# A change to a kernel

A Trainium2 kernel in raw Bass. Each change is traced through the code before it is run; then its result is given, and at the end why.

## The inputs

From the reference program:

~~~python
D_MODEL = 1024
BATCH = 1
SEQ = 256
DEPTH = 2
RET_HEAD_DIM = 128
RET_WIDTH = D_MODEL // 2
RET_HEADS = RET_WIDTH // RET_HEAD_DIM
HGRN_HEAD_DIM = 128
HGRN_WIDTH = D_MODEL - RET_WIDTH
HGRN_HEADS = HGRN_WIDTH // HGRN_HEAD_DIM
MIX_WIDTH = RET_WIDTH + HGRN_WIDTH
IN_WIDTHS = [RET_WIDTH] * 4 + [HGRN_WIDTH] * 5
IN_COLS = sum(IN_WIDTHS)
RET_CHUNK = 128
HGRN_CHUNK = 64
ROPE_BASE = 10000.0
N_EXPERTS = 16
CAPACITY_FACTOR = 2
EXPERT_FF = 1024
NORM_EPS = 1e-6
GRID_W = 64
CTX_LEN = 256
N_MIXERS = 2
N_POOL_GROUPS = 4
POOL_WINDOWS = (2, 4, 8, 16)
POOL_GROUP_DIM = D_MODEL // N_POOL_GROUPS
HEAD_DIM = 128
N_Q_HEADS = D_MODEL // HEAD_DIM
N_KV_HEADS = 2
Q_PER_KV = N_Q_HEADS // N_KV_HEADS
QKV_DIM = (N_Q_HEADS + 2 * N_KV_HEADS) * HEAD_DIM
ROPE_THETA = 10000.0
Q_BLOCK = 128
D_FF = 4 * D_MODEL
N_MOD = 6
EPS = 1e-6
N_POOL_LAYERS = (DEPTH + 1) // 2
N_ATTN_LAYERS = DEPTH // 2
_drawn_inputs = setup_inputs
def setup_inputs(seed=0):
    out = dict(first_inputs(seed))
    for name, value in second_inputs(seed + 1).items():
        if name != "x":
            out[name + "_2"] = value
    return out
def setup_inputs(seed=0):
    import zlib
    import numpy as np
    out = dict(_drawn_inputs(seed))
    spreads = {}
    factors = {'ret_norm_g': 3.622,
     'hgrn_norm_g': 3.33,
     'lower_bounds': 7.72,
     'norm2_g': 2.814,
     'final_norm_g': 2.946,
     'g_mix_pre_2': 3.313,
     'g_mlp_post_2': 2.847,
     'g_q_2': 8.0,
     'g_k_2': 8.0,
     'g_mix_post_2': 5.041,
     'pool_scale_2': 2.768}
    for name, (base, spread) in spreads.items():
        noise = np.random.default_rng([zlib.crc32(name.encode()), seed]).standard_normal(out[name].shape)
        drawn = base * np.exp(spread * noise) if base else spread * noise
        out[name] = __import__('jax').numpy.asarray(drawn.astype(out[name].dtype))
    for name, factor in factors.items():
        out[name] = (out[name] * factor).astype(out[name].dtype)
    return out
~~~

## The kernel

This version passes the check below. Parts that the changes do not touch are left out, as marked.

~~~python
import itertools
from contextlib import ExitStack
import numpy as np
import concourse.bass as bass
from concourse import mybir
ALU = mybir.AluOpType
ACT = mybir.ActivationFunctionType
F32 = mybir.dt.float32
F32R = mybir.dt.float32r
BF16 = mybir.dt.bfloat16
U8 = mybir.dt.uint8
U32 = mybir.dt.uint32
# ... lines 13 to 17 left out
NT = S // P
# ... lines 19 to 27 left out
NQ, NKV = 8, 2
# ... lines 29 to 34 left out
GRID_W = 64
SLOT = 4096
RING1 = 7
RING2 = 4
LATE = RING1 + 2
EARLY = RING1 + 3
LEVELS = (1, 2, 4, 8, 16, 32, 64)
COLS = {}
_n = 0
for _name, _w in (("norm1_g", 16), ("norm2_g", 16), ("ret_g", 8), ("hgrn_g", 8), ("lower", 8),
                  ("b_ada", 96), ("g_mix_pre", 16), ("g_mix_post", 16), ("g_mlp_pre", 16),
                  ("g_mlp_post", 16), ("c", 8), ("c_ctx", 8)):
    COLS[_name] = (_n, _n + _w)
    _n += _w
NCOLS = _n
CONSTS = {}
_n = 0
for _name, _w in (("ident", P), ("cos", NT * P), ("sin", NT * P), ("decay", H4 * 3 * P),
                  ("sel", 2), ("token", NT), ("delta", NEXP)):
    CONSTS[_name] = (_n, _n + _w)
    _n += _w
NCONST = _n
RQ, RK, RV, RG, HQ, HFF, HFB, HI, HG = range(9)
PROJECTIONS = (RQ, RK, HFF, HFB, HQ, RV, HI, RG, HG)
EARLY_AFTER = tuple((kind, t) for kind in (RV, HI, RG, HG) for t in range(2))
# ... lines 60 to 67 stand in the diff
SPREADS = ((0, 0, GROUP, 6), (0, GROUP, NEXP, 7), (1, 0, NEXP, 6))
CTX_UNITS = 8
CTX_MID = ({3: "pool", **{6 + n: n for n in range(8)}},
           {**{3 + n: 8 + n for n in range(8)}, 13: "kv"})
HIDDEN_BANKS = (0, 1, 6, 7)
X_ORDER = (0, 1, 2, 3, 6, 7, 4, 5)
SPLITS = len(PROJECTIONS) + 2
RV_ROWS, HI_ROWS, RG_ROWS, HG_ROWS, OUT_0, OUT_1 = range(SPLITS - 6, SPLITS)
def build_program(nc, x, cols, w_in, w_out, w_router, w_gate, w_up, w_down, final_g, ctx_x, w_ada,
                  w_pool, pool_scale, w_qkv, g_qk, w_o, w_mlp_in, w_mlp_out, consts, masks,
                  bands, rope2, saved, out):
    es = ExitStack()
    at = [640]
    here = {}
    def place(name, shape, dtype=F32, where=None):
        size = int(np.prod(shape[1:])) * (1 if dtype == U8 else 2 if dtype == BF16 else 4)
        offset = at[0] if where is None else here[where]
        here[name] = offset
        if where is None:
            at[0] += (size + 31) // 32 * 32
        return nc.alloc_sbuf_tensor_at(name, list(shape), dtype, offset=offset)
    ring = place("ring", [P, RING1, SLOT])
    ident_all = place("consts_sb", [P, NCONST])
    col = place("cols_sb", [P, NCOLS])
    mods = place("mods", [P, DEPTH, NMOD * KC, 2])
# ... lines 93 to 194 left out
    qst = place("q_stat", [P, 3, NT * NQ])
# ... lines 196 to 221 left out
    qT2 = place("qT2", [P, NQ, S])
# ... lines 223 to 225 left out
    oT = place("oT", [P, NQ, S], where="x_full")
# ... lines 227 to 242 left out
    landed = [S_(f"landed{i}") for i in range(RING1 + 4)]
# ... lines 244 to 253 left out
    items, free_at, count = {}, {}, [0, [0] * (RING1 + 4), [0] * (RING1 + 4)]
    def item(name, slot, dmas):
        count[1][slot] += 16 * dmas
        items[name] = (slot, count[0], count[1][slot])
        free_at[name] = count[2][slot]
        count[0] += 1
        count[2][slot] = count[0]
    rounded_free = []
    for layer in range(DEPTH):
        rounded_free.append(count[2][4:6])
        a, b, c, d = sorted(range(4), key=lambda slot: count[2][slot])
        early = iter(ADA_EARLY[layer])
        for n, kind in enumerate(PROJECTIONS):
            if (kind, 0) in EARLY_AFTER:
                item(("ada", *next(early)), d, 1)
            item(("mix", layer, n), (a, b, c, d, a, b, c, a, b)[n], 1)
            if (kind, 1) in EARLY_AFTER:
                item(("ada", *next(early)), d, 1)
        rounded = [4 + (SPLITS * layer + j) % 2 for j in (OUT_0, OUT_1)]
        own = RING1 - 1
        for n in range(2):
            item(("w_out", layer, n), (c, a)[n], 1)
            count[2][rounded[n]] = count[0]
        for piece, slot in zip(ADA_REST[layer], (b, d)):
            item(("ada", *piece), slot, 1)
        slots = itertools.chain((rounded[0], c, RING1, RING1 + 1, own, EARLY, a, b, d, rounded[1],
                                 LATE),
                                itertools.cycle((c, rounded[0], own, a, b, d, rounded[1])))
        for e in range(NEXP):
            for n in (0, 2):
                for part, slot in enumerate(sorted(itertools.islice(slots, 2))):
                    item(("moe", layer, e, n + part), slot, 2 if (e, n) == (0, 0) else 1)
            for n in (4, 5):
                item(("moe", layer, e, n), next(slots), 1)
            if e in CTX_MID[layer]:
                item(("ctx", CTX_MID[layer][e]), next(slots), 1)
    def block2_first(layer):
        return [("mix2", 0, 0)] if layer == 0 else [("mix2", 1, n) for n in (2, 0, 1, 3, 4)]
    order2 = sorted(range(RING2), key=lambda slot: count[2][slot])
    assert count[2][order2[1]] < count[0] - 1 and count[2][order2[2]] < count[0]
# ... lines 294 to 300 stand in the diff
            item(last_pieces[3], next(ring2), 1)
        for n in range(16):
            item(("mlp", layer, n), next(ring2), 1)
    def wait_landed(pe, name):
        slot, _, value = items[name]
        pe.wait_ge(landed[slot], value)
        return slot_of(slot)
    def slot_of(slot):
        if slot in (LATE, EARLY):
            return (late, early_late)[slot - LATE][:, :]
        return ring[:, slot, :] if slot < RING1 else extra[:, slot - RING1, :]
    def pair_of(low, high):
        assert high < LATE
        return ring[:, low:high + 1:high - low, :] if low < RING1 else extra[:, :, :]
    filled, frees, where_is, read_by = [0] * 8, [0] * 8, {}, {}
    def take(pe, name, bank, readers=1):
        if frees[bank]:
            pe.wait_ge(bank_free[bank], frees[bank])
        frees[bank] += readers
        read_by[name] = (bank_free[bank], frees[bank])
        where_is[name] = (bank, None, None)
        return psum[bank]
    def fill(ins, name):
        bank = where_is[name][0]
        filled[bank] += 1
# ... lines 326 to 334 left out
    def freed(eng, name):
        eng.wait_ge(*read_by[name])
# ... lines 337 to 383 left out
    def _(pe):
# ... lines 385 to 408 left out
        def product(ps, left, right, first, last):
# ... lines 410 to 412 left out
            return mm(ps, ll, rh, start=False, stop=last, skip_group_check=True)
        def ada_item(piece, bank):
            tag = ("ada", *piece)
            w = wait_landed(pe, tag).rearrange("p (c n) -> p c n", c=KC)
            if piece == (0, 0):
                pe.wait_ge(S_("silu_c_ready"), 2)
            ps = take(pe, ("row", *piece), bank)
            for k in range(2):
                for g in range(4):
                    ins = mm(ps[32 * g:32 * g + 32, :], cT[:, 2 * g + k, :], w[:, 2 * g + k, :],
                             start=k == 0, stop=k == 1)
            fill_and_release(ins, ("row", *piece), tag)
# ... lines 425 to 437 left out
        for l in range(DEPTH):
# ... lines 439 to 574 left out
            def early_ada():
# ... lines 576 to 578 left out
                ada_item(ADA_EARLY[l][k], 6)
                early_done[0] += 1
            def rest_ada(k):
                ada_item(ADA_REST[l][k], 2)
            def rest_columns(k):
                ada_columns(("rest", l), ADA_REST[l], k, 3)
            for n, kind in enumerate(PROJECTIONS):
# ... lines 586 to 628 left out
            def logits(t):
                for b in range(2):
                    freed(pe, ("x2", l, t, b))
                name = ("logit", l, t)
                ps = take(pe, name, 4 + t)
                pe.wait_ge(S_("router_landed"), 16 * (l + 1))
                for c in range(KC):
                    ins = mm(ps[:, 0:NEXP], xT[:, c, t * P:(t + 1) * P], wr[:, c, :],
                             start=c == 0, stop=c == KC - 1)
                fill(ins, name)
            amid = {3: lambda: turn_rows(0), 7: lambda: logits(0)}
            first, second = range(KC // 2), range(KC // 2, KC)
            names = [("w_out", l, 0, t) for t in range(NT)]
            out_0 = len(PROJECTIONS)
            rows_times(take(pe, names[0], 0), 0, out_0, 1, chunks=first)
            turn_mixed(1, lambda t: freed(pe, ("hgrn_o", l, t)))
            rows_times(take(pe, names[1], 1), 1, out_0, None, chunks=first)
            fill(rows_times(psum[0], 0, out_0, 1, chunks=second), names[0])
            fill_and_release(rows_times(psum[1], 1, out_0, None, chunks=second), names[1],
                             ("w_out", l, 0))
            for t in range(NT):
                name = ("w_out", l, 1, t)
                ins = rows_times(take(pe, name, t), t, out_0 + 1, None, amid if t else {})
                if t == NT - 1:
                    fill_and_release(ins, name, ("w_out", l, 1))
# ... lines 654 to 670 stand in the diff
                what, first, end, bank = SPREADS[part]
                ps = take(pe, name, bank)
                ins = mm(ps[:, first * CAP:end * CAP], ones[0:NEXP, :],
                         spread[:, what, first:end, :].rearrange("e a b -> e (a b)"),
                         start=True, stop=True)
                fill(ins, name)
            def gather(g, half):
                if (g, half) == (0, 0):
                    for t in range(NT):
                        xs_ready(t)
                    freed(pe, ("spread", l, 0))
                elif (g, half) == (1, 0):
                    freed(pe, ("spread", l, 1))
                name = ("xe", l, g, half)
                ps = take(pe, name, 4 + half)
                for k in range(4):
                    c = 4 * half + k
                    for t in range(NT):
                        ins = mm(ps[:, k * ROWS:(k + 1) * ROWS], xs[:, t, c * P:(c + 1) * P],
                                 onehot[:, t, g * ROWS:(g + 1) * ROWS], start=t == 0,
                                 stop=t == NT - 1)
                fill(ins, name)
            def turn_gates(g, half):
                if (g, half) == (0, 0):
# ... lines 695 to 744 left out
            def down(e):
# ... lines 746 to 748 left out
                if i == 0:
                    banks = [take(pe, name, half) for half, name in enumerate(names)]
# ... lines 751 to 1015 left out
        def last_columns(k, bank, rows_=ada_s):
            ada_columns(("last", k), ADA_LAST[k:k + 1], 0, bank, rows_)
        ada_item(ADA_LAST[0], 2)
# ... lines 1019 to 1033 left out
        last_columns(0, 3)
# ... lines 1035 to 1055 left out
        def project(t, n, name, bank, it, last):
# ... lines 1057 to 1061 left out
            if last:
# ... lines 1063 to 1081 left out
                    ins = turn(ps[:, at_:at_ + P], kv[:, t, 0, g * P:(g + 1) * P], ident)
            fill(ins, "kT")
        ada_item(ADA_LAST[1], 1)
        turn_tile(0)
        last_columns(1, 1)
        pe.wait_ge(S_("out_added"), out_done[1] + 8)
        post_rows("rows_mix1", 4)
        for t in range(NT):
            for b in range(2):
                freed(pe, ("xa", t, b))
            project(t, 2, ("kv", t), 6 + t, ("mix2", 1, 2), t == NT - 1)
            project(t, 0, ("q", 0, t), 2 + t, ("mix2", 1, 0), t == NT - 1)
            if t == 0:
                turn_tile(1)
            else:
                turn_keys()
            project(t, 1, ("q", 1, t), 4 + t, ("mix2", 1, 1), t == NT - 1)
        def turn_queries(pair, bank):
            pe.wait_ge(S_("q_rot_ready"), 3 + pair // 2)
            name = ("qT", pair)
            ps = take(pe, name, bank)
            for head in (2 * pair, 2 * pair + 1):
                for t in range(NT):
                    at_ = (head % 2) * S + t * P
                    ins = turn(ps[:, at_:at_ + P], qr[:, t, head * P:(head + 1) * P], ident)
# ... lines 1107 to 1112 stand in the diff
        def scores(u):
            head, t = divmod(u, NT)
            name = ("s", u)
            ps = take(pe, name, (0, 1, 6, 7)[u % 4])
            ins = mm(ps[:, :], qT2[:, head, t * P:(t + 1) * P], kT2[:, head // 4, :],
                     start=True, stop=True)
            fill(ins, name)
        def turn_probs(u):
            name = ("pT", u)
            pe.wait_ge(S_("prob_ready"), u + 1)
            ps = take(pe, name, 2 + u % 2)
            for j in range(4):
                ins = turn(ps[:, j * P:(j + 1) * P], pr[:, u % 2, j * P:(j + 1) * P], ident)
            fill(ins, name)
        def values(head):
            name = ("o", head)
            freed(pe, ("pT", 2 * head))
            freed(pe, ("pT", 2 * head + 1))
            ps = take(pe, name, 4 + head % 2)
            g = head // 4
            for j in range(4):
                left = (kv[:, j, 1, g * P:(g + 1) * P] if j < NT
                        else cv[:, j - NT, g * P:(g + 1) * P])
                ins = mm(ps[:, 0:S], left, prT[:, j, :], start=j == 0, stop=j == 3)
            fill(ins, name)
        scores(0)
        scores(1)
        for u in range(NQ * NT):
            if u == 1:
                for pair in (2, 3):
                    turn_queries(pair, 2 + pair)
            if u + 2 == NQ:
                for pair in (2, 3):
# ... lines 1146 to 1154 stand in the diff
        for t in range(NT):
            for n in range(2):
                it = ("mix2", 1, 3 + n)
                w = wait_landed(pe, it).rearrange("p (c n) -> p c n", c=KC)
                name = ("wo", n, t)
                ps = take(pe, name, 6 - 2 * t + n, readers=2)
                for c in range(KC):
                    if c >= NQ - 2:
                        freed(pe, ("o", c))
                    ins = mm(ps[:, :], oT[:, c, t * P:(t + 1) * P], w[:, c, :], start=c == 0,
                             stop=c == KC - 1)
                if t == NT - 1:
                    fill_and_release(ins, name, it)
                else:
                    fill(ins, name)
            if t == 0:
                post_rows("rows_mlp1", 2)
        ada_item(ADA_LAST[2], 0)
        ada_item(ADA_LAST[3], 1)
        last_columns(2, 2)
        transposes("xm1", lambda t: xs2[:, t, :], xs2_ready, first=4)
        last_columns(3, 3, ada_t)
        mlp(1)
    @block.scalar
    def _(act):
# ... lines 1180 to 1234 left out
        def exp_and_silu():
            expect("lower_shifted")
            f(lb[:, 2, :, :], lb[:, 2, :, :], ACT.Exp).then_inc(S_("lower_exp"), 1)
            for i, name in enumerate(("c", "c_ctx")):
                f(cT[:, :, i], C(name), ACT.Silu).then_inc(S_("silu_c_ready"), 1)
        def ada_row(piece, rows_=ada_s):
            name = ("row", *piece)
            ps = full(act, name)
            free(f(rows_[:, :], ps[:, :], ACT.Copy), name)
# ... lines 1244 to 1251 left out
        for l in range(DEPTH):
# ... lines 1253 to 1270 left out
            for d, kind in enumerate((HFF, HFB)):
# ... lines 1272 to 1311 left out
            for kind in PROJECTIONS:
                if kind in where:
                    for t in range(NT):
# ... lines 1315 to 1329 left out
                        if (kind, t) in EARLY_AFTER:
                            ada_row(next(early))
# ... lines 1332 to 1340 left out
                return C("ret_g", H4 * l + c) if c < H4 else C("hgrn_g", H4 * l + c - H4)
            high_chunks(("mix", l), mix_gain, (0, 1))
            for t in range(NT):
                name = ("hgrn_o", l, t)
                ps = full(act, name)
                step(f(kdec[:, t, 0:2, :].rearrange("p a n -> p (a n)"), ps[:, :],
                       ACT.Square, accum_out=ssq[:, t:t + 1]))
                f(std[:, t:t + 1], ssq[:, t:t + 1], ACT.Sqrt, bias=eps[:, :],
                  scale=1.0 / W4).then_inc(S_("std_ready"), 1)
            high_item(l, OUT_1)
            high_chunks(("mix", l), mix_gain, (2, 3))
            def out_ready(t):
                for n in range(2):
                    freed(act, ("w_out", l, n, t))
            def odd_rows(t):
                name = ("x2", l, t, 1)
                ps = full(act, name)
                for c in range(4):
                    ins = f(xT[:, 4 + c, t * P:(t + 1) * P], ps[:, c * P:(c + 1) * P], ACT.Identity,
                            scale=C("norm2_g", KC * l + 4 + c))
                    if c < 3:
                        step(ins)
                free(ins, name)
            for t in range(NT):
                norm_stats(1, lambda _, t=t: out_ready(t), lambda _, t=t: h[:, t, :],
# ... lines 1366 to 1379 stand in the diff
                           accum_out=ssq[:, 2 + t:3 + t]))
                f(std[:, 2:4], ssq[:, 2:4], ACT.Sqrt, bias=eps[:, :],
                  scale=1.0 / D).then_inc(S_("std_ready"), 1)
            def ctx_odd(tag, l2, which):
                odd_chunks(tag, lambda c: cxT[:, c, :],
                           lambda c: mod_gain[:, l2, which, 1, c:c + 1],
                           lambda c: mods[:, l2, 3 * which * KC + c, 1:2])
            def ctx_row(i):
                for half in range(2):
                    name = ("crow", i, half)
                    ps = full(act, name)
                    free(f(crow[:, half * 512:(half + 1) * 512], ps[:, :], ACT.Copy), name)
            def ctx_step(e):
                if (l, e) == (0, 2):
                    act.wait_ge(S_("ctx_landed"), 16)
                    ctx_stats(cx)
                elif (l, e) == (0, 3):
                    odd_chunks("cpool_d", lambda c: cdiffT[:, c, :],
                               lambda c: mod_gain[:, 0, 0, 1, c:c + 1])
                    for half in range(2):
                        name = ("cscale", half)
                        ps = full(act, name)
                        free(f(crow[:, half * 512:(half + 1) * 512], ps[:, :], ACT.Copy), name)
                elif (l, e) == (0, 4):
                    for t in range(NT):
# ... lines 1405 to 1492 left out
        def bank_stats(t, names):
            for half, name in enumerate(names):
# ... lines 1495 to 1524 left out
        def mlp(l):
# ... lines 1526 to 1535 left out
            def blocks(i, last):
                for n in range(4):
                    plan = hidden_plan if n < 2 else output_plan
                    for unit in range(4):
                        if not (last and n == 3):
# ... lines 1541 to 1560 left out
        ada_row(ADA_LAST[0])
# ... lines 1562 to 1574 left out
        ada_row(ADA_LAST[1])
# ... lines 1576 to 1578 left out
        for t in range(NT):
            name = ("kv", t)
            ps = full(act, name)
            step(f(kv[:, t, :, :], ps[:, :].rearrange("p (a b) -> p a b", a=2), ACT.Copy))
            free(f(xs2[:, t, 0:2 * P], ps[:, 0:2 * P], ACT.Square), name)
            expect("k_sum2_ready")
            heads = slice(t * NKV, (t + 1) * NKV)
            f(kst[:, 1, heads], kst[:, 0, heads], ACT.Sqrt, bias=eps[:, :],
              scale=1.0 / P).then_inc(S_("k_std_ready"), 1)
            for n in range(2):
                name = ("q", n, t)
                ps = full(act, name)
                part = slice(n * 512, (n + 1) * 512)
                f(q_sq[:, t, part], ps[:, :], ACT.Square).then_inc(S_("q_sq_ready"), 1)
                free(f(q_raw[:, t, part], ps[:, :], ACT.Copy), name)
                expect("q_sum_ready")
                heads = slice(t * NQ + 4 * n, t * NQ + 4 * n + 4)
                f(qst[:, 1, heads], qst[:, 0, heads], ACT.Sqrt, bias=eps[:, :],
                  scale=1.0 / P).then_inc(S_("q_std_ready"), 1)
                if (n, t) == (0, 0):
                    odd_modulated(1)
        def query_copies(pair):
            name = ("qT", pair)
            ps = full(act, name)
            free(f(qT2[:, 2 * pair:2 * pair + 2, :], ps[:, :].rearrange("p (a t) -> p a t", a=2),
# ... lines 1604 to 1609 stand in the diff
            ps = full(act, name)
            free(f(pr[:, u % 2, :], ps[:, :], ACT.Exp, bias=soft[:, u % 4, 1:2],
                   scale=HEAD_SCALE, accum_out=soft[:, u % 4, 2:3]), name)
        exponentials(0)
        for u in range(NQ * NT):
            if u + 1 < NQ * NT:
                exponentials(u + 1)
            if u == 1:
                for pair in (2, 3):
                    query_copies(pair)
            name = ("pT", u)
            ps = full(act, name)
# ... lines 1622 to 1627 stand in the diff
            if t:
                ada_row(ADA_LAST[2])
            pre_norm(t, 1)
            if t == 0:
                row_of("rows_mlp1", 0, 1)
        ada_row(ADA_LAST[3], ada_t)
        high_modulated("xm1", 1, lambda b: freed(act, ("last", 2 + b // 2)))
        mlp(1)
        for t in range(NT):
            post_norm(t, 1)
    @block.vector
    def _(dve):
        turn = InTurn(dve, "dve_step")
        tick, step, free = turn.tick, turn.tick, turn.free
        v = nc.vector
        tt, ts, stt = turn(v.tensor_tensor), turn(v.tensor_scalar), turn(v.scalar_tensor_tensor)
        copy, reciprocal, reduce = turn(v.tensor_copy), turn(v.reciprocal), turn(v.tensor_reduce)
        memset, top8, top8_at = turn(v.memset), turn(v.max), turn(v.max_index)
        replace, copy_where = turn(v.match_replace), turn(v.copy_predicated)
        seen = {}
        def expect(name, k=1):
            seen[name] = seen.get(name, 0) + k
            dve.wait_ge(S_(name), seen[name])
        def normalise(tiles, src, out, signal, first=0):
# ... lines 1652 to 1673 left out
        def split_chunks(tag, gain, after=lambda b: None, banks=range(4)):
# ... lines 1675 to 1686 left out
        def ada_bias(tag, batch):
            ps = full(dve, tag)
            runs = []
            for k, (layer, n) in enumerate(batch):
                if runs and runs[-1][0] == layer and runs[-1][1] + runs[-1][3] == n:
                    runs[-1][3] += 1
                else:
                    runs.append([layer, n, k, 1])
            for layer, n, k, some in runs:
                ins = tt(mods[:, layer, 4 * n:4 * (n + some), :],
                         ps[:, 8 * k:8 * (k + some)].rearrange("p (a b) -> p a b", b=2),
                         C("b_ada", NMOD * KC * layer + 4 * n, 4 * some).unsqueeze(2)
                         .broadcast_to([P, 4 * some, 2]), ALU.add)
                if k + some < len(batch):
                    tick(ins)
            free(ins, tag)
        def gains(layer, which, pre):
            at_ = (3 * which + 1) * KC
            for s in range(2):
                tick(stt(mod_gain[:, layer, which, s, :], mods[:, layer, at_:at_ + KC, s], 1.0,
                         C(pre, KC * layer, KC), ALU.add, ALU.mult))
# ... lines 1708 to 1729 left out
        for l in range(DEPTH):
# ... lines 1731 to 1748 left out
            for i, kind in enumerate((RQ, RK)):
# ... lines 1750 to 1823 left out
            for kind in PROJECTIONS[5:]:
# ... lines 1825 to 1829 left out
                if kind == HG:
# ... lines 1831 to 1846 left out
                    ada_bias(("early", l), ADA_EARLY[l])
# ... lines 1848 to 1935 left out
                name = ("xe", l, g, half)
                ps = full(dve, name)
                part = slice(4 * half, 4 * half + 4)
                free(tt(xeT[:, g % 2, part, :], ps[:, :].rearrange("p (c s) -> p c s", c=4),
                        gain2[:, part, :], ALU.mult), name)
            for half in range(2):
                gathered(0, half)
            def gates_of():
                freed(dve, ("spread", l, 1))
                name = ("spread", l, 2)
                ps = full(dve, name)
                for t in range(NT):
                    marks = onehot[:, t, :].rearrange("p (g i s) -> p g i s", g=NGROUP, i=GROUP)
                    gates = ps[:, :].rearrange("p (g i s) -> p g i s", g=NGROUP, i=GROUP)
                    tick(tt(gated[:, t, :, 0:GROUP, :], marks, gates, ALU.mult))
                    ins = tt(gated[:, t, :, GROUP:, :], marks[:, :, 0:GROUP - 1, :],
                             gates[:, :, 0:GROUP - 1, :], ALU.mult)
                    if t == 0:
                        tick(ins)
                free(ins, name)
            def add_sums(g, t):
                for half in range(2):
                    name = ("sum", l, g, t, half)
                    ps = full(dve, name)
# ... lines 1960 to 1967 stand in the diff
                          first=2)
            def ctx_even(tag, l2, which):
                even_chunks(tag, lambda c: cxT[:, c, :],
                            lambda c: mod_gain[:, l2, which, 1, c:c + 1],
                            lambda c: mods[:, l2, 3 * which * KC + c, 1:2])
            def ctx_add(i):
                freed(dve, ("crow", i, 0))
                freed(dve, ("crow", i, 1))
                expect("std_ready")
                step(reciprocal(rinv[:, 2:4], std[:, 2:4]))
                for t in range(NT):
                    tick(stt(cy[:, t, :], cy[:, t, :], rinv[:, 2 + t:3 + t], crow[:, :],
                             ALU.mult, ALU.mult))
                    tt(cx[:, t, :], cx[:, t, :], cy[:, t, :],
                       ALU.add).then_inc(S_("ctx_x_ready"), 1)
            def ctx_step(e):
                if (l, e) in ((0, 2), (0, 5), (1, 2), (1, 12)):
                    ctx_normalise()
                elif (l, e) == (0, 3):
                    even_chunks("cpool_d", lambda c: cdiffT[:, c, :],
                                lambda c: mod_gain[:, 0, 0, 1, c:c + 1])
                elif (l, e) in ((0, 6), (1, 3)):
                    ctx_even(("cxm", l), 0, 1)
                elif (l, e) == (1, 13):
# ... lines 1992 to 2084 left out
        def last_bias(k):
            ada_bias(("last", k), ADA_LAST[k:k + 1])
# ... lines 2087 to 2091 left out
        def gate_banks(t, names, tag):
            for half, name in enumerate(names):
# ... lines 2094 to 2131 left out
        def mlp(l, tag):
# ... lines 2133 to 2163 left out
            def blocks(i, last):
                for n in range(4):
                    plan = hidden_plan if n < 2 else output_plan
                    for unit in range(4 if n < 2 else tiles):
                        if not (last and n == 3):
# ... lines 2169 to 2171 left out
                        elif not (last and n == 3):
# ... lines 2173 to 2190 left out
        last_bias(0)
# ... lines 2192 to 2209 left out
        last_bias(1)
# ... lines 2211 to 2248 left out
        def q_rows(t, n):
            expect("q_sq_ready")
            heads = slice(t * NQ + 4 * n, t * NQ + 4 * n + 4)
# ... lines 2252 to 2259 left out
            step(tt(rows_, rows_, qst[:, 2, heads].unsqueeze(2).broadcast_to([P, 4, P]),
                    ALU.mult))
            tmp = ((q_tmp2[:, 0, :], q_tmp2[:, 1, :]) if (t, n) == (NT - 1, 1)
                   else (q_tmp[:, 0, 0:512], q_tmp[:, 1, 0:512]))
            rotate(q_, t, 4, 0, tmp, qr[:, t, part]).then_inc(S_("q_rot_ready"), 1)
        k_rows(0)
        even_modulated(1)
        q_rows(0, 0)
        q_rows(0, 1)
        k_rows(1)
        q_rows(1, 0)
        ps = full(dve, "kT")
        free(copy(kT2[:, :, 0:S], ps[:, :].rearrange("p (g s) -> p g s", g=NKV)), "kT")
        q_rows(1, 1)
        def score_max(u):
            name = ("s", u)
            ps = full(dve, name)
            step(reduce(soft[:, u % 4, 0:1], ps[:, :], AX.X, ALU.max))
            ts(soft[:, u % 4, 1:2], soft[:, u % 4, 0:1], -HEAD_SCALE, None,
               ALU.mult).then_inc(S_("score_max_ready"), 1)
        def take_values(head):
            name = ("o", head)
            ps = full(dve, name)
            free(copy(oT[:, head, :], ps[:, 0:S]), name)
# ... lines 2284 to 2289 stand in the diff
            ts(pr[:, u % 2, :], pr[:, u % 2, :], soft[:, u % 4, 3:4], None,
               ALU.mult).then_inc(S_("prob_ready"), 1)
            if u + 2 < NQ * NT:
# ... lines 2293 to 2298 stand in the diff
            gate_banks(t, [("wo", n, t) for n in range(2)], "rows_mix1")
            add_scaled(t, ys[:, t, :])
            if t:
                last_bias(2)
            normalise_x4(t, 1)
        split_modulated("xm1", 1, lambda: last_bias(3))
        dve.wait_ge(S_("ys_cleared"), 2)
        mlp(1, "rows_mlp1")
        gate_sum(1, "rows_mlp1")
        add_scaled(1, gated_sum)
    @block.gpsimd
    def _(pool):
        g = nc.gpsimd
        turn = InTurn(pool, "pool_step")
        g.memset(ones[:, :], 1.0)
        g.memset(eps[:, :], EPS)
        g.memset(cT[:, :, :], 0.0).then_inc(S_("ones_ready"), 1)
        for l in range(DEPTH):
            if l == 0:
                full(pool, ("cpool_d", 3))
            else:
                pool.wait_ge(S_("ctx_landed"), 32)
            freed(pool, ("early", l))
            at_ = (3 * l + 2) * KC
# ... lines 2323 to 2338 left out
            turn.tick()
            tt(dg[:, :, :], ident.unsqueeze(1).broadcast_to([P, KC, P]),
               gate_col[:, :].unsqueeze(2).broadcast_to([P, KC, P]),
               ALU.mult).then_inc(S_("diag_ready"), 1)
        def split_odd_banks(tag):
            for b in (1, 3):
                freed(pool, (tag, b))
                part = slice(2 * b, 2 * b + 2)
                ins = tt(x_low[:, part, :], x_full[:, part, :], x_high[:, part, :].bitcast(F32),
                         ALU.subtract)
                ins.then_inc(S_("x_split_by_pool"), 1)
        def clear_sums(tiles, added):
            pool.wait_ge(S_("x4_ready"), added)
            turn(g.memset)(ys[:, 0:tiles, :], 0.0).then_inc(S_("ys_cleared"), 1)
        for half in range(2):
            freed(pool, ("pool_scale", half))
        slot, _, value = items[("mix2", 0, 0)]
        pool.wait_ge(landed[slot], value)
        pool.wait_ge(S_("xs2_ready"), NT)
        w = ring[:, slot, 0:2048].rearrange("p (g k e) -> p g k e", g=4, k=2)
        scale = rows[:, 2, :].rearrange("p (g e) -> p g e", g=4)
        for half in range(2):
            some = w[:, 2 * half:2 * half + 2, :, :]
            tt(some, some, scale[:, 2 * half:2 * half + 2, :].unsqueeze(2)
               .broadcast_to([P, 2, 2, 256]), ALU.mult).then_inc(S_("pool_w_ready"), 1)
# ... lines 2364 to 2373 stand in the diff
    @block.sync
    def _(sp):
        sp.dma_start(h[:, :, :], x.rearrange("(t p) d -> p t d", p=P)).then_inc(
            S_("x_landed"), 16)
        def load(name, sources, view):
            slot = items[name][0]
            if free_at[name]:
                sp.wait_ge(weights_used, free_at[name])
            for out_, src in zip(view(slot_of(slot)), sources):
                sp.dma_start(out_, src).then_inc(landed[slot], 16)
        def chunked(w):
            return [w.rearrange("(c p) n -> p c n", p=P)]
        def eight(slot_):
            return [slot_.rearrange("p (c n) -> p c n", c=KC)]
        def four(slot_):
            return [slot_.rearrange("p (c n) -> p c n", c=4)]
        for l in range(DEPTH):
            def early(name):
                what, owner, n = name
                if what == "mix":
                    kind = PROJECTIONS[n]
                    src = w_in[l, :, kind * 512:(kind + 1) * 512]
                else:
                    src = (w_ada if what == "ada" else w_out)[owner, :, n * 512:(n + 1) * 512]
                if name == ("mix", l, 0):
# ... lines 2399 to 2422 left out
            FIRST_OWN = next(n for n in range(6) if items[("moe", l, 0, n)][0] == RING1 - 1)
# ... lines 2424 to 2429 left out
            for name in sorted(names, key=turn_of):
# ... lines 2431 to 2434 left out
                if (l, name[0]) == (1, "moe"):
# ... lines 2436 to 2438 left out
                    for part, what in enumerate((cx, cy)):
# ... lines 2440 to 2469 left out
            for e in range(NEXP):
                for n in (2, 3, 0, 1, 4, 5) if e == 0 else range(6):
# ... lines 2472 to 2474 left out
                    if (e, n) == (2, 1):
                        ctx_rows_and_bands()
                    if (e, n) not in ((0, FIRST_OWN), (0, 5), (1, 3), (1, 4)):
                        load_expert(e, n)
                    if (e, n) == (0, 3):
                        freed(sp, ("hgrn_o", l, NT - 1))
                        sp.dma_start(wr[:, :, :], w_router[l].rearrange("(p c) e -> p c e", c=KC)
                                     ).then_inc(S_("router_landed"), 16)
                        load_expert(0, 5)
                        for piece in ADA_REST[l]:
                            early(("ada", *piece))
                    if (e, n) == (0, 1):
                        load_expert(1, 3)
                if e in CTX_MID[l]:
                    load_ctx(CTX_MID[l][e])
        for l in range(DEPTH):
            def block2_load(name):
                n = name[2]
                if name == ("mix2", 0, 0):
                    load(name, [w_pool.rearrange("g (k p) e -> p (g k) e", p=P)],
                         lambda s_: [s_[:, 0:2048].rearrange("p (c e) -> p c e", c=8)])
                elif name[0] == "ada":
                    load(name, chunked(w_ada[1, :, n * 512:(n + 1) * 512]), eight)
                elif n < 3:
# ... lines 2499 to 2505 stand in the diff
                block2_load(last_pieces[0])
                sp.dma_start(band[:, :, :, :].rearrange("p a b c -> p (a b c)"),
                             bands).then_inc(S_("bands_landed"), 16)
                block2_load(("mix2", 0, 0))
                names = []
            for name in sorted(names, key=lambda name: (free_at[name], items[name][1])):
                block2_load(name)
            def mlp_load(n, src_in, src_out):
                slot = items[("mlp", l, n)][0]
                whole, src = ((eight, src_in) if n < 2 else (four, src_out))
# ... lines 2516 to 2521 stand in the diff
            if l == 0:
                sp.dma_start(rope_c[:, :, :, :].rearrange("p a b c -> p (a b c)"),
                             rope2).then_inc(S_("rope2_landed"), 16)
            with sp.Fori(0, 3) as i:
                for n in range(4):
                    number = items[("mlp", l, n)][1]
                    sp.wait_ge(weights_used, 4 * i + (number + 1))
                    at_ = bass.ds(i * 1024 + (1024 + n % 2 * 512), 512)
                    mlp_load(n, w_mlp_in[l, :, at_], w_mlp_out[l, at_, :])
        for t in range(NT):
            sp.wait_ge(S_("x4_ready"), X4_TOTAL - NT + t + 1)
            sp.dma_start(out[t * P:(t + 1) * P, :], x4[:, t, :]).then_inc(S_("stored"), 16)
        sp.wait_ge(S_("stored"), 16 * NT)
    es.close()
X4_BEFORE = {"mlp0": 2 + 2, "mlp1": 2 + 2 + 2 + 2}
X4_TOTAL = 2 + 2 + 2 + 2 + 2
def shape_constants():
    f = np.float32
    tok = np.arange(S)
    half = P // 2
    inv = f(10000.0) ** (-np.arange(half, dtype=f) / f(half))
    ang = tok.astype(f)[:, None] * inv[None, :]
    cos = np.concatenate([np.cos(ang)] * 2, 1)
    sin = np.concatenate([-np.sin(ang), np.sin(ang)], 1)
    def by_tile(a):
        return a.reshape(NT, P, -1).transpose(1, 0, 2).reshape(P, -1)
    gamma = np.log1p(-(2.0 ** (-5.0 - np.arange(H4, dtype=f)))).astype(f)
    dist = np.abs(np.arange(3 * P)[None, :] - P - np.arange(P)[:, None]).astype(f)
    decay = np.exp(gamma[None, :, None] * dist[:, None, :]) * HEAD_SCALE
    sel = np.zeros((P, 2), f)
# ... lines 2552 to 2565 left out
    for g, w in enumerate(WINDOWS):
# ... lines 2567 to 2612 left out
~~~

## The check

Each version is built for the chip and then run in the instruction-level simulator with its race detector on. The run must end, and the outputs must be finite and agree with the reference within bounds. A version can fail by a data race, a semaphore race, a deadlock, NaN or inf, wrong values, a read of memory that it has not written, or a refusal by the build. The simulator fills memory that was never written with NaN and refuses most reads of bytes that still belong to an earlier tile.

## Change 1, to the kernel above

~~~diff
--- before.py
+++ after.py
@@ -60,8 +60,8 @@
 def pieces(layer, first, end):
     return [(layer, n) for n in range(first, end)]
 ADA_EARLY = (pieces(0, 0, 8), pieces(0, 10, 12) + pieces(1, 0, 6))
-ADA_REST = (pieces(0, 8, 10), pieces(1, 10, 12))
-ADA_LAST = pieces(1, 8, 10) + pieces(1, 6, 8)
+ADA_REST = (pieces(0, 8, 10), [])
+ADA_LAST = pieces(1, 8, 10) + pieces(1, 6, 8) + pieces(1, 10, 12)
 GROUP = 4
 NGROUP = NEXP // GROUP
 ROWS = GROUP * CAP
@@ -294,7 +294,10 @@
     ring2, last_pieces = itertools.cycle(order2), [("ada", *piece) for piece in ADA_LAST]
     for layer in range(DEPTH):
         item(last_pieces[layer], RING1 - 1 if layer else next(ring2), 1)
-        for name in block2_first(layer):
+        for k, name in enumerate(block2_first(layer)):
+            if k == 3:
+                item(last_pieces[4], RING1 - 1, 1)
+                item(last_pieces[5], RING1 - 1, 1)
             item(name, next(ring2), 1)
         if layer:
             item(last_pieces[2], RING1 - 1, 1)
@@ -654,17 +657,20 @@
                 else:
                     fill(ins, name)
             turn_rows(1)
-            rest_ada(0)
+            if ADA_REST[l]:
+                rest_ada(0)
             logits(1)
-            rest_columns(0)
+            if ADA_REST[l]:
+                rest_columns(0)
             pe.wait_ge(S_("affinity_ready"), NT * (l + 1))
             name = ("affT", l)
             ps = take(pe, name, 5)
             for t in range(NT):
                 ins = turn(ps[0:NEXP, t * P:(t + 1) * P], aff[:, t, :], ident)
             fill(ins, name)
-            rest_ada(1)
-            rest_columns(1)
+            if ADA_REST[l]:
+                rest_ada(1)
+                rest_columns(1)
             def spread_out(part):
                 pe.wait_ge(S_("spread_ready"), 3 * l + part + 1)
                 name = ("spread", l, part)
@@ -1107,6 +1113,7 @@
             fill(ins, name)
         for pair in range(2):
             turn_queries(pair, 2 + pair)
+        ada_item(ADA_LAST[4], 6)
         for pair in range(2):
             freed(pe, ("qT", pair))
         freed(pe, "kT")
@@ -1146,9 +1153,14 @@
                     freed(pe, ("qT", pair))
             if u + 2 < NQ * NT:
                 scores(u + 2)
+            if u == 0:
+                last_columns(4, 7)
             if u and u % 2 == 0:
                 values(u // 2 - 1)
             turn_probs(u)
+            if u == NQ * NT - 2:
+                ada_item(ADA_LAST[5], 0)
+        last_columns(5, 1)
         values(NQ - 1)
         freed(pe, ("o", NQ - 4))
         freed(pe, ("o", NQ - 3))
@@ -1366,14 +1378,16 @@
                            lambda _, t=t: xs[:, t, :], first=t)
                 odd_rows(t)
             step(f(spare[:, :], eps[:, :], ACT.Exp))
-            ada_row(ADA_REST[l][0])
+            if ADA_REST[l]:
+                ada_row(ADA_REST[l][0])
             for t in range(NT):
                 expect("router_max_ready")
                 name = ("logit", l, t)
                 ps = full(act, name)
                 free(f(logit[:, t, :], ps[:, 0:NEXP], ACT.Exp, scale=rinv[:, t:t + 1],
                        bias=rstats[:, t, 1:2], accum_out=rstats[:, t, 2:3]), name)
-            ada_row(ADA_REST[l][1])
+            if ADA_REST[l]:
+                ada_row(ADA_REST[l][1])
             def ctx_stats(src):
                 for t in range(NT):
                     step(f(cxn[:, t, :], src[:, t, :], ACT.Square,
@@ -1604,6 +1618,7 @@
                    ACT.Copy), name)
         for pair in range(2):
             query_copies(pair)
+        ada_row(ADA_LAST[4])
         def exponentials(u):
             expect("score_max_ready")
             name = ("s", u)
@@ -1622,6 +1637,8 @@
             t = u % NT
             free(f(prT[:, :, t * P:(t + 1) * P], ps[:, :].rearrange("p (a t) -> p a t", a=4),
                    ACT.Copy), name)
+            if u == NQ * NT - 2:
+                ada_row(ADA_LAST[5])
         first_high(1)
         for t in range(NT):
             bank_stats(t, [("wo", n, t) for n in range(2)])
@@ -1960,8 +1977,8 @@
                     part = slice(half * 512, (half + 1) * 512)
                     free(tt(h[:, t, part], h[:, t, part], ps[:, :], ALU.add), name)
             gains(l, 0, "g_mix_pre")
-            ada_bias(("rest", l), ADA_REST[l])
             if l == 0:
+                ada_bias(("rest", l), ADA_REST[l])
                 gains(0, 1, "g_mlp_pre")
             def ctx_normalise():
                 normalise(NT, lambda t: cx[:, t, :], lambda t: cxn[:, t, :], "ctx_rows_ready",
@@ -2284,6 +2301,7 @@
         score_max(0)
         score_max(1)
         gains(1, 1, "g_mlp_pre")
+        last_bias(4)
         for u in range(NQ * NT):
             freed(dve, ("s", u))
             step(reciprocal(soft[:, u % 4, 3:4], soft[:, u % 4, 2:3]))
@@ -2293,6 +2311,7 @@
                 score_max(u + 2)
             if u >= 2 and u % 2 == 0:
                 take_values(u // 2 - 1)
+        last_bias(5)
         take_values(NQ - 1)
         first_low(1)
         for t in range(NT):
@@ -2364,10 +2383,11 @@
         diagonal(0, 1, 0, "g_mlp_post")
         split_odd_banks("xm0")
         clear_sums(NT, X4_BEFORE["mlp0"])
-        freed(pool, ("rest", 1))
         full(pool, ("rows_mlp0", 0, 1))
         diagonal(1, 0, 0, "g_mix_post")
         full(pool, ("rows_mix1", 0, 1))
+        freed(pool, ("last", 4))
+        freed(pool, ("last", 5))
         diagonal(1, 1, 0, "g_mlp_post")
         split_odd_banks("xm1")
         clear_sums(NT, X4_BEFORE["mlp1"])
@@ -2499,7 +2519,7 @@
                     load(name, chunked(w_qkv[:, n * 512:(n + 1) * 512]), eight)
                 else:
                     load(name, chunked(w_o[:, (n - 3) * 512:(n - 2) * 512]), eight)
-            names = block2_first(l) + (last_pieces[1:] if l else last_pieces[:1])
+            names = block2_first(l) + (last_pieces[1:2] + last_pieces[3:] if l else last_pieces[:1])
             if l == 0:
                 sp.wait_ge(S_("ctx_x_ready"), 2 * NT)
                 full(sp, (("cxa", 1), 3))
@@ -2516,6 +2536,8 @@
                 sp.dma_start(whole(ring[:, slot, :])[0],
                              src.rearrange("(c p) n -> p c n", p=P)).then_inc(landed[slot], 16)
             for n in range(4):
+                if (l, n) == (1, 1):
+                    block2_load(last_pieces[2])
                 sp.wait_ge(weights_used, free_at[("mlp", l, n)])
                 mlp_load(n, w_mlp_in[l, :, n % 2 * 512:(n % 2 + 1) * 512],
                          w_mlp_out[l, n % 2 * 512:(n % 2 + 1) * 512, :])
~~~

### Trace

1. Hunks in order.
- `ADA_REST`/`ADA_LAST`: layer 1 pieces 10 and 11 become `ADA_LAST[4]` and `[5]`.
- Item table: last4 and last5 go on slot `RING1 - 1` = 6, before `("mix2", 1, 3)`.
- PE, expert layer: `rest_ada` and `rest_columns` become conditional (banks 2, 3).
- PE, attention: `ada_item` 4 on bank 6, `last_columns(4, 7)`, `ada_item` 5 on bank 0, `last_columns(5, 1)`.
- ACT: two rest rows become conditional; rows 4 and 5 are added, writing `ada_s`.
- DVE: `ada_bias(("rest", l), ...)` runs for layer 0 only; `last_bias(4)` and `last_bias(5)` are added.
- Pool: `freed(("rest", 1))` is removed; waits on last 4 and last 5 come before `diagonal(1, 1, 0, ...)`.
- SP: last2 leaves the sorted list and is loaded before mlp piece 1 of layer 1.

2. Indices. `ADA_LAST` = (1,8),(1,9),(1,6),(1,7),(1,10),(1,11). Indices 0 to 3 are unchanged, so `last_columns(0..3)` and `freed(act, ("last", 2 + b // 2))` keep their meaning. `last_bias(4)` passes a batch of one, giving one run with n = 10, some = 1, which writes `mods[:, 1, 40:44, :]`. Index 5 writes 44:48. The layer 1 MLP gate starts at (3·1+2)·8 = 40, so both halves of it are covered.

3. Does item order equal PE release order? Let last1 be number N. The table gives mix2 2, 0, 1 at N+1..N+3, last4 N+4, last5 N+5, wo 3 and 4 at N+6 and N+7, last2 N+8, last3 N+9, mlp from N+10. PE releases last1, then projections 2, 0, 1 at t = 1, then `ada_item` 4, then 5 at u = 14, then `("mix2", 1, 3)` and 4, then last2 and last3. The orders agree, so `weights_used` counts mean what the table says.

4. Slot counts. `next(ring2)` is called as often as before. With ring order r0..r3, layer 0 takes r0, r1 and sixteen mlp pieces ending on r1. Layer 1 then has mix2 2 on r2, 0 on r3, 1 on r0, wo3 on r1, wo4 on r2, last3 on r3, mlp 0..3 on r0..r3. Emptying `ADA_REST[1]` drops two items, which shifts later counts by two without changing their relative order. The `order2` assertion compares counts that shift together.

5. Can SP block? `free_at`: mix2 2, 0, 1 at N-3, N-2, N-1; wo3 N; last4 N+1; wo4 N+2; last3 N+3; last5 N+5. This is also the sorted order, after last1. Then mlp0 waits N+4, last2 N+6, mlp1 N+7, mlp2 N+8, mlp3 N+10. Last5 needs only the release of last4. Last2 needs last5, released at u = 14 with its data already loaded. Wo3 and wo4 are queued before either. Every awaited release has its weights queued earlier, so there is no cycle. The `Fori` waits use the mlp items' own consecutive numbers and remain valid.

6. Is slot 6 overwritten while read? The load of last4 waits for N+1, the release of last1; last5 waits for N+5, last2 for N+6. Each release comes with the last matmul of its item. The passing version also kept slot 6 for last2 through this span, with `free_at` N+1, so last4 brings no new address into it. In layer 1 experts, slots b and d now go straight to expert items. Their first load waits on the same earlier release that the removed rest load waited on.

7. Bank 6 and the start of attention. `ada_item(ADA_LAST[4], 6)` follows `("kv", 0)`, whose ACT free `take` awaits. ACT copies row 4 after query copies 0 and 1 and before `exponentials(0)`. PE issues scores 0 and 1 on banks 0 and 1, then at u = 0 `scores(2)` on bank 6, which waits for row 4's free. `last_columns(4, 7)` follows `("kv", 1)`. DVE does `score_max(0)`, `score_max(1)`, gains and then `last_bias(4)`. Could that close a cycle? Up to `last_columns(4, 7)` PE needs scores 0 to 2 and row 4, with nothing from later DVE work; `turn_probs(0)` comes after. DVE gets the columns and proceeds to probability 0. At u = 1 `scores(3)` waits for last 4's free on bank 7. This closes.

8. Middle and end of the loop. At u = 6 `scores(8)` takes bank 0, as before. At u = 14 there is no new score; PE does `values(6)`, `turn_probs(14)`, then row 5 on bank 0, whose previous owner is s12, freed by ACT. ACT runs `exponentials(15)`, the pT 14 copy, then row 5. DVE reaches u = 15 and supplies the last probability without row 5. After the loop `last_columns(5, 1)` takes bank 1 from s13. DVE has done `take_values(6)` at u = 14, then waits in `last_bias(5)`, then does `take_values(7)`; PE issues the columns before `values(7)`, so the orders agree. Later `ada_item` 2 on bank 0 and 3 on bank 1 wait for row 5's and last 5's frees.

9. Can two increments meet one `bank_free` wait? Each `take` waits for all previous frees of that bank before a new owner can be filled, so frees on banks 0, 1, 6 and 7 are serialised although ACT and DVE alternate. Pool's waits use the recorded values. No semaphore race is found there.

10. Is `ada_s` overwritten before PE reads it? Row 4's fill follows `last_columns(1, 1)` in PE order, row 5's follows `last_columns(4, 7)`, row 2's follows `last_columns(5, 1)`. The Trainium skill's tensor engine page states that MATMULs start and complete in program order. Thus the full signal that ACT awaits implies the earlier columns are done. `ada_row(ADA_LAST[3], ada_t)` keeps its own buffer. The body of `ada_columns` and the placement of `ada_s` are left out, so an overlay with an attention buffer cannot be excluded. `ada_s` is now live between `turn_keys` and the output product, where it was idle before.

11. Pool. Does the removed wait leave a gate unprotected? `diagonal(1, 0, 0, ...)` needs `mods[:, 1, 16:24]`, pieces 4 and 5, from `ADA_EARLY[1]`, and Pool already did `freed(pool, ("early", l))` with l = 1. `diagonal(1, 1, 0, ...)` now follows both DVE frees. Could Pool hold up PE? `post_rows("rows_mlp1", 2)` runs after wo tile 0, behind `last_columns(5, 1)` in PE order, and DVE frees last 5 without needing those rows. The `dg` rewrite still stands behind `full(pool, ("rows_mix1", 0, 1))`.

12. Removed layer 1 work. PE skips banks 2 and 3, ACT two rows, DVE one bias, consistently on all three. `gains(1, 0, "g_mix_pre")` needs columns 8:16, pieces 2 and 3, from the early batch. `gains(1, 1, ...)` needs 32:40, last 0 and 1. A reader of `("rest", 1)` in omitted lines would have no name to find; the printed users were all changed. SP's `for piece in ADA_REST[l]` simply loops zero times.

13. Operand legality. The new calls reuse existing shapes: PE into PSUM, ACT PSUM to SBUF, DVE with one PSUM input. No new memory is placed.

14. Weighing. No fault follows from the printed lines. The riskiest new access is the rewriting of `ada_s` during attention; against PE it is closed by `full(act, name)` in `ada_row`, behind in-order matmuls. The overlay of `ada_s` and omitted uses of `("rest", 1)` remain as the uncertainty. Forecast: the version should pass.

Verdict before the run: it passes the check (chance of passing: 82 in 100).

### Result

The version passed the check. It also gave the right result on a Trainium2 chip.

## Why change 1 passed

A near version deadlocked:

~~~text
DeadlockException: Deadlock detected!
simulate(): machine quiescent with 5 timeline(s) still parked — deadlock:
  Core 0: PE waits for SP, SP waits for PE.
  The program has branches, so an instruction said to be still to come may never run.
  Core 0: PE is stuck at I-6888 (EventSemaphore, just before kernel.py:425): landed6 (Sem106) is 528 and must be >= 544. SP I-12510 (DMACopy, kernel.py:2403) would add 16, but comes 1 instruction after I-12508, where SP is stuck.
[cut]
~~~

From that version to this one:

~~~diff
--- before.py
+++ after.py
@@ -2537,4 +2537,6 @@
                              src.rearrange("(c p) n -> p c n", p=P)).then_inc(landed[slot], 16)
             for n in range(4):
+                if (l, n) == (1, 1):
+                    block2_load(last_pieces[2])
                 sp.wait_ge(weights_used, free_at[("mlp", l, n)])
                 mlp_load(n, w_mlp_in[l, :, n % 2 * 512:(n % 2 + 1) * 512],
@@ -2543,6 +2545,4 @@
                 sp.dma_start(rope_c[:, :, :, :].rearrange("p a b c -> p (a b c)"),
                              rope2).then_inc(S_("rope2_landed"), 16)
-            else:
-                block2_load(last_pieces[2])
             with sp.Fori(0, 3) as i:
                 for n in range(4):
~~~

SP and PE could most easily have locked over slot 6. Let `last_pieces[1]` be item N. Then pieces 4 and 5 are N+4 and N+5, the `w_o` loads N+6 and N+7, pieces 2 and 3 N+8 and N+9. PE runs `ada_item(ADA_LAST[2], 0)` before `ada_item(ADA_LAST[3], 1)`.

SP must therefore queue piece 2 before it waits for piece 3's release. Piece 3 sits in the ring slot that mlp item 3 reuses, so that load waits for `weights_used` of N+10. The lines `if (l, n) == (1, 1): block2_load(last_pieces[2])` put the load ahead of it. The load itself needs only N+6, the release of piece 5, whose weights are queued in the sorted list.

The near version called `block2_load(last_pieces[2])` after the four-load loop, behind that wait. Its message fits: PE wants `landed6` at 544 and it stands at 528, one 16-step short; SP I-12510 would add it but comes after I-12508, where SP is stuck. I-12508 is likely the N+10 wait, and PE likely waits for piece 2. The rule, a load must not stand behind a wait for a release that needs it, comes from the code and this message.

The trace in hindsight. The forecast was right. Step 5 decided it: mlp3 waits for N+10, while "last2 N+6" comes before mlp1; recounted from the item table, its values hold, and "Every awaited release has its weights queued earlier" is the property that the near version broke. It did not single out N+10 as the wait that makes the load's place critical. Step 10 rested on the left-out placement of `ada_s` and body of `ada_columns`, step 12 on omitted users of `("rest", 1)`. The simulator pass settles both doubts for the simulator; the chip run gave the right result.

To carry over. When a weight load moves in a single in-order load queue, list the release count each later load waits for and check that no such release needs, in the consumer's order, a piece still queued behind that wait.
